# A change to a kernel

A Trainium2 kernel in raw Bass. Each change is traced through the code before it is run; then its result is given, and at the end why.

## The inputs

From the reference program:

~~~python
D_MODEL = 1024
BATCH = 1
SEQ = 512
DEPTH = 1
CTX_LEN = 256
GRID_W = 64
N_MIXERS = 2
EPS = 1e-6
N_MOD = 6
HG_EXPAND = 128
HG_HEADS = D_MODEL // HG_EXPAND
HG_DV = D_MODEL // HG_HEADS
HG_CHUNK = 64
N_HG_PROJ = 5
POOL_WINDOWS = (2, 4, 8, 16)
POOL_GROUPS = len(POOL_WINDOWS)
POOL_GDIM = D_MODEL // POOL_GROUPS
N_EXPERTS = 16
N_EXPERT_GROUPS = 4
EXPERTS_PER_GROUP = N_EXPERTS // N_EXPERT_GROUPS
TOP_K = 2
D_EXPERT = 256
DEPTH_2 = 2
CHUNK = 64
N_CONV_LAYERS = (DEPTH_2 + 1) // 2
N_GDN_LAYERS = DEPTH_2 // 2
CONV_WIDTH = 3
GDN_HEADS = 8
GDN_HEAD_DIM = D_MODEL // GDN_HEADS
GDN_QK_DIM = GDN_HEADS * GDN_HEAD_DIM
GDN_V_DIM = GDN_HEADS * GDN_HEAD_DIM
GDN_CONV_WIDTH = 4
GDN_IN_DIM = 2 * GDN_QK_DIM + 2 * GDN_V_DIM + 2 * GDN_HEADS
N_GROUPS = 8
EXPERTS_PER_GROUP_2 = 8
N_EXPERTS_2 = N_GROUPS * EXPERTS_PER_GROUP_2
D_EXPERT_2 = D_MODEL // 4
D_SHARED = D_MODEL // 2
MOE_BLOCK = 128
NORM_EPS = 1e-6
_drawn_inputs = setup_inputs
def setup_inputs(seed=0):
    out = dict(first_inputs(seed))
    for name, value in second_inputs(seed + 1).items():
        if name != "x":
            out[name + "_2"] = value
    return out
def setup_inputs(seed=0):
    import zlib
    import numpy as np
    out = dict(_drawn_inputs(seed))
    spreads = {}
    factors = {'ctx': 27.267,
     'c_ctx': 6.793,
     'hg_lb_bwd': 2.975,
     'gdn_norm_w_2': 14.11,
     'moe_group_b_2': 5.052,
     'moe_expert_b_2': 5.57,
     'hg_lb_fwd': 4.157}
    for name, (base, spread) in spreads.items():
        noise = np.random.default_rng([zlib.crc32(name.encode()), seed]).standard_normal(out[name].shape)
        drawn = base * np.exp(spread * noise) if base else spread * noise
        out[name] = __import__('jax').numpy.asarray(drawn.astype(out[name].dtype))
    for name, factor in factors.items():
        out[name] = (out[name] * factor).astype(out[name].dtype)
    return out
~~~

## The kernel

This version passes the check below. Parts that the changes do not touch are left out, as marked.

~~~python
F = 1024
NTOK = 512
NCTX = 256
EPS = 1e-6
class Dry:
    def __getattr__(self, name):
        return lambda *a, **k: self
    def __enter__(self):
        return self
    def __exit__(self, *a):
        return False
    def __gt__(self, other):
# ... lines 13 to 18 left out
    def mark(self, *label):
        self.n += 1
        if label:
            self.marks[label] = (self.sem, self.n)
        return self.sem, 1
# ... lines 24 to 27 left out
    def wait_ge(self, *marks):
        for m in marks:
            if m is not None and m[1] > self.passed.get(m[0], 0):
                self.e.wait_ge(m[0], m[1])
                self.passed[m[0]] = m[1]
# ... lines 33 to 40 left out
    def next(self, *label):
        self.n += 1
        if label:
            self.marks[label] = (self.sem, 16 * self.n)
        return self.sem, 16
# ... lines 46 to 52 left out
        self.which, self.held, self.n = list(which), held, 0
# ... lines 54 to 56 left out
        before, self.held[i] = self.held.get(i), done
        return i, before
def program(nc, I, out):
# ... lines 60 to 75 left out
    RINGN = 8
# ... lines 77 to 83 left out
    ring = sb("ring", [128, RINGN * 2048])
# ... lines 85 to 107 left out
    def view(off, *shape):
        n = 1
        for s in shape:
            n *= s
        v = ar[:, off:off + n]
        if len(shape) == 1:
            return v
        names = "abcd"[:len(shape)]
        return v.rearrange(f"p ({' '.join(names)}) -> p {' '.join(names)}", **dict(zip(names, shape)))
# ... lines 117 to 121 left out
    state = {}
    P, V, A, G = (Line(n, sem(n + "_done"), marks) for n in ("pe", "ve", "ac", "gp"))
    S = Line("sp", None, marks)
# ... lines 125 to 130 left out
    d_over = [[sem(f"d_over{j}_{i}") for i in range(n)] for j, n in enumerate((7, 8, 8))]
    def at(*label):
        m = marks.get(label)
        if m is None and not state["dry"]:
            raise KeyError(label)
        return m
# ... lines 137 to 144 left out
    def D(name):
        return state["d"][name]
    def banks(*which):
        return Turn(which, state["banks"])
    def slots(*which):
        return Turn(which, state["slots"])
# ... lines 151 to 160 left out
        return P.e.matmul(o, l, r, start=st, stop=sp)
# ... lines 162 to 172 left out
    def tt(o, a, b, op, *label):
        V.wait_ge(V.here())
        V.e.tensor_tensor(o, a, b, op).then_inc(*V.mark(*label))
# ... lines 176 to 181 left out
    def stt(o, a, s, b, op0, op1, *label):
        V.wait_ge(V.here())
        V.e.scalar_tensor_tensor(o, a, s, b, op0, op1).then_inc(*V.mark(*label))
# ... lines 185 to 193 left out
    def gtt(o, a, b, op, *label):
        G.wait_ge(G.here())
        G.e.tensor_tensor(o, a, b, op).then_inc(*G.mark(*label))
# ... lines 197 to 202 left out
    def sel(o, i, pattern, base, cm, *label, op=ALU.is_ge, fillv=0.0):
        G.wait_ge(G.here())
        G.e.affine_select(out=o, in_=i, pattern=pattern, compare_op=op, fill=fillv,
                          base=base, channel_multiplier=cm).then_inc(*G.mark(*label))
# ... lines 207 to 211 left out
    def load(turn, src, k, done, *label, n=2048):
        slot_of[label], before = turn.take(done)
        if before:
            S.wait_ge(at(*before))
        S.e.dma_start(unit(*label, k=k, n=n), src).then_inc(*state["ring"][slot_of[label]].next("ld", *label))
# ... lines 217 to 228 left out
        hi, lo = pair(*label)
# ... lines 230 to 252 left out
    for name, src in (("gnorm", I["hg_gnorm"][0]), ("rb", I["router_b"]),
                      ("gb0", I["moe_group_b_2"][0]), ("eb0", I["moe_expert_b_2"][0]),
                      ("gb1", I["moe_group_b_2"][1]), ("eb1", I["moe_expert_b_2"][1]),
                      ("alog", I["gdn_a_log_2"][0]), ("dt", I["gdn_dt_bias_2"][0])):
# ... lines 257 to 262 left out
    m1 = mod1[:, :].rearrange("p (f v) -> p f v", v=2)
    m2 = [mod2[:, 48 * i:48 * i + 48] for i in range(2)]
    rs = small[:, 64:80]
# ... lines 266 to 306 left out
        G.e.iota(ioti, pattern=[[1, 128]], base=0, channel_multiplier=0).then_inc(*G.mark())
# ... lines 308 to 317 left out
    MODS = [(I["w_mod"][0], 0, 2, colA[:, BM:BM + 48], m1)]
# ... lines 319 to 322 left out
    def mod_pe(n):
        which = MODS[n // 24][1]
# ... lines 325 to 342 left out
    def mod_ve(g):
        _, _, nv, bias, dest = MODS[g // 6]
# ... lines 345 to 351 left out
    def first_sp():
        S.e.dma_start(xc, I["ctx"][0].rearrange("(t p) d -> p t d", p=128)).then_inc(*D("xc").next("ld", "xc"))
        S.e.dma_start(xl, I["x"][0].rearrange("(t p) d -> p t d", p=128)).then_inc(*D("xl").next("ld", "xl"))
        S.wait_ge(at("stage0"))
        for j, r, src in STAGED:
            S.e.dma_start(stage[r:r + src.shape[0], j, :], src).then_inc(*D("stage").next("ld", "stage"))
        turn = slots(*range(8))
        for n in range(8):
            mod_sp(n, turn)
        for o, src in ROWS:
            S.e.dma_start(o, src.partition_broadcast(128)).then_inc(*D("rows").next("ld", "rows"))
    def first_pe():
        turn = state["all"] = banks(0, 1, 2, 4, 5, 6, 7)
# ... lines 365 to 382 left out
    def first_ve():
# ... lines 384 to 390 left out
        V.wait_ge(at("rs"))
# ... lines 392 to 426 left out
        turn = slots(0, 1)
        turn.n = 1
# ... lines 429 to 436 left out
        turn = state["all"]
# ... lines 438 to 501 left out
    def value_gp():
# ... lines 503 to 506 left out
        for ne, c_, p in ((16, 128, 128),):
            o = y_ds[ne][ne * c_:, :]
            G.e.dma_start(o.rearrange("(t p) d -> p t d", p=p), bc(zrow[0:p].unsqueeze(1), o.shape[0] // p, F)).then_inc(*D("zero").next("zero"))
# ... lines 510 to 525 left out
    tiles = lambda a: a.rearrange("p (t c) -> p t c", c=128)
# ... lines 527 to 535 left out
    def half_sp(key, h, done):
        c0 = {"q": 0, 0: 2 * F, 1: 3 * F}[key] + 128 * h
        S.wait_ge(at(*done))
        S.e.dma_start(hraw[key], w_in[:, c0:c0 + 128].rearrange("(k p) n -> p k n", p=128)).then_inc(*D(f"z{key}" if key != "q" else "zq").next("ld", "h", key, h))
# ... lines 540 to 549 left out
        turn = slots(0, 4)
# ... lines 551 to 564 left out
        hi, lo = h2p[5]
# ... lines 566 to 581 left out
        hi, lo = h2p[7]
# ... lines 583 to 590 left out
        turn = state["body"]
# ... lines 592 to 631 left out
        for _ in proj_pe(0):
# ... lines 633 to 635 left out
        for _ in proj_pe(1):
# ... lines 637 to 732 left out
        for _ in elem_ac(0):
# ... lines 734 to 763 left out
        hi, lo = h2p[slot]
# ... lines 765 to 821 left out
        before = None
# ... lines 823 to 848 left out
        for _ in elem_ve(0):
# ... lines 850 to 902 left out
    def transposed2_ac(dst, name, ab_=None, full=None):
        for k in range(9):
# ... lines 905 to 907 left out
            if k:
                j = k - 1
                A.wait_ge(at("ps", name, j), at("ev", name, j) if full is not None else None)
# ... lines 911 to 925 left out
        hi, lo = pair(name, u)
# ... lines 927 to 956 left out
    ab_d = nc.dram_tensor("ab_d", (3, 2, F), f32, kind="Internal").ap()
    abm = [small[:, 128:144], small[:, 144:160], small[:, 224:240]]
    oT = part(6144), part(20480)
    x = view(0, 4, F)
    grow = view(27136, F)
    tmpo = view(11264, 2, 2, 256)
    W_OUT = I["hg_w_out"][0]
    def gate_sp():
        turn = slots(0, 1)
        for u in range(3):
            load2(turn, cols_of(w_in, 4 * F + 256 * u + 256), "g", u + 1)
        load2(turn, cols_of(W_OUT, 0), "wo", 0)
        S.wait_ge(at("ps", "g", 3, 1))
        S.e.dma_start(x, I["x"][0].rearrange("(t p) d -> p t d", p=128)).then_inc(*D("x").next("ld", "x"))
        turn = slots(2, 3, 0)
        for s_ in (2, 3):
            state["slots"][s_] = ("ps", "g", 3, 1)
# ... lines 974 to 982 left out
    def gate_pe():
        turn = state["all"]
        gated_half_pe(hg2, "g", 0, 1, turn, latent)
        for u in range(1, 4):
            gated_pe(hg2, "g", u, turn, latent)
            if u == 2:
                row_pe(view(10240, F), "g1row", turn)
# ... lines 990 to 1001 left out
    def gate_ve():
        V.end("hgrn")
        meet(V, "hgrn")
        for i in range(2):
            for s in range(2):
                ab(abn[i][s], colD[:, 32 * i + 16 * s:32 * i + 16 * s + 8], m2[i], 3 * s)
                tt(gts[i][s], m2[i][:, 24 * s + 16:24 * s + 24], colD[:, 32 * i + 16 * s + 8:32 * i + 16 * s + 16], ALU.mult, "gts")
# ... lines 1009 to 1061 left out
    def gate_gp():
        G.end("hgrn")
        meet(G, "hgrn")
        row_gp(m1[:, 16:24, 0], view(10240, F), "g1row", at("gts"))
        G.wait_ge(G.here())
        for i, a in enumerate((ABS1[:, 32:48], abn[0][1], abn[1][1])):
            G.e.dma_start(ab_d[i].rearrange("s (k p) -> p s k", p=128), a.rearrange("p (s k) -> p s k", k=8),
                          allow_slow_non_contiguous=True).then_inc(*D("ab_d").next("ab_d"))
        G.wait_ge(at("ab_d"))
        for i, a in enumerate(abm):
            G.e.dma_start(a.rearrange("p (s k) -> p s k", k=8), ab_d[i].rearrange("s (p k) -> p s k", p=128),
                          allow_slow_non_contiguous=True).then_inc(*D("abp").next("ld", "abp"))
    XN, H2T = view(4096, 4, F), view(8192, 8, 512)
    RT0 = 12288
    XG = [view(16384 + 1024 * i, F) for i in range(3)]
# ... lines 1077 to 1080 left out
    YB = [view(23040 + 1024 * i, F) for i in range(2)]
    YP = [second[AR0 + 23040][:, 1024 * i:1024 * i + 1024] for i in range(2)]
    WT = second[AR0 + 29184][:, :]
    GROW, DIAG = view(25088, F), view(26112, F)
    SHA = view(27136, 4, 512)
# ... lines 1086 to 1091 stand in the diff
    def norm_x(name, t):
        A.wait_ge(at("sq2", name, t))
        act(XN[:, t, :], x[:, t, :], ACT.Copy, "xn", name, t, scale=rs[:, 4 + t:5 + t])
    def norm_mixed_ve(name, t):
        V.wait_ge(at("sq2", name, t))
        ts(XN[:, t, :].rearrange("q (k p) -> q k p", k=8), x[:, t, :].rearrange("q (p k) -> q k p", k=8), rs[:, 4 + t:5 + t], None, ALU.mult, None, "xn", name, t)
# ... lines 1098 to 1107 stand in the diff
                first(i)
            if i:
                second(i - 1)
    def tiles_ac(name, first, after):
        for i in range(6):
            if i < 4:
# ... lines 1114 to 1120 stand in the diff
        square(x[:, t, :], 4 + t, "sq2", name, t)
    def norm1_ac():
        for t in range(4):
            A.wait_ge(at("x1", t))
# ... lines 1125 to 1144 left out
    def rows_ve(name, u):
        for p in range(2):
            V.wait_ge(at("ps", name, u, p))
            tt(XN[:, 2 * p:2 * p + 2, 256 * u:256 * u + 256], two(bank(name, u, p)), bc(GROW[:, 256 * u:256 * u + 256].unsqueeze(1), 2, 256), ALU.mult, "rows", name, u, p)
# ... lines 1149 to 1154 left out
    def add_rows_ve(proj, name, m):
        for t in range(4):
            V.wait_ge(at("ps", proj, "t", t))
            tt(XN[:, t, 512:1024], bank(proj, "t", t), GROW[:, 512:1024], ALU.mult, "rows", proj, "t", t)
# ... lines 1159 to 1163 left out
            red(rs[:, t:t + 1], ssq[:, t, 0:3], ALU.add, "ssq", name, t)
            V.wait_ge(at("sq", name, t))
            stt(x[:, t, :], XN[:, t, :], rs[:, t:t + 1], x[:, t, :], ALU.mult, ALU.add, "x", name, t)
# ... lines 1167 to 1170 left out
    def add_rows_ac(proj, name, m):
        for t in range(4):
# ... lines 1173 to 1177 left out
            rsqrt(rs[:, t:t + 1], F, "sq", name, t)
            again_ac(name, t)
        for t in range(1, 4):
            h2T_ac(m, t)
    class Moe:
        def __init__(self, i, before, NE, ab_, weights, shared, gate_col, router):
            self.i, self.before, self.NE, self.ab, self.weights, self.shared = i, before, NE, ab_, weights, shared
# ... lines 1185 to 1187 left out
            self.NS, self.NV = NE // self.G_, self.NOV // self.G_
            self.NB = self.NS + self.NV
            self.NP = self.NS + (0 if i else 2)
# ... lines 1191 to 1196 left out
            tmp, NB, NOV = self.tmp, self.NB, self.NOV
# ... lines 1198 to 1203 left out
            self.es, self.o1, self.c1 = (tmp(4, eg) for _ in range(3))
# ... lines 1205 to 1210 left out
            self.nov, self.ove, self.ovs, self.cn = (tmp(NE) for _ in range(4))
            self.pp, self.ee, self.oo, self.bb, self.ff, self.hh, self.rr, self.uu = (tmp(4, 2) for _ in range(8))
            if i == 0:
                self.yi = tmp(4, 2).bitcast(i32)
            else:
                self.tokf, self.ws = tmp(NB, 4), tmp(NB)
            self.tz, self.idx = tmp(NB), tmp(NB).bitcast(i32)
            self.ei, self.eii, self.nvi = tmp(NOV), tmp(NOV).bitcast(i32), tmp(1).bitcast(i32)
            self.ybuf = [view(o + 1024 * j, F) for o, k in ((16384, 4), (14336, 2), (29768, 2)) for j in range(k)]
# ... lines 1220 to 1222 left out
            self.after = ("ps", {"h": "wo", "c": "co", "g": "go"}[before], 3, 1)
# ... lines 1224 to 1231 left out
    MO = [Moe(0, "h", 16, abm[0], (I["moe_w_gate"][0], I["moe_w_up"][0], I["moe_w_down"][0]), None, m1[:, 40:48, 0], [I["router_w"]])]
# ... lines 1233 to 1236 left out
    def maybe(line, cond, body, *arrivals):
        n0, passed, a0 = line.n, dict(line.passed), [a.n for a in arrivals]
        with line.e.If(cond):
            body()
        with line.e.Else():
            line.skip(n0)
            for a, b in zip(arrivals, a0):
                a.skip(line.e, b)
        line.passed = passed
# ... lines 1246 to 1248 left out
    def overflow(m, line, count, body, *arrivals):
        def rest(j):
            body(m.NS + j)
            if j + 1 < m.NV:
                maybe(line, count > m.G_ * (j + 1), lambda: rest(j + 1), *arrivals)
        j0 = m.NP - m.NS
        maybe(line, count > m.G_ * j0, lambda: rest(j0), *arrivals)
    def router_sp(m):
        if m.i:
            S.wait_ge(at("ps", "L", m.i - 1))
        c = 0
        for src in m.router:
            n = src.shape[1]
            S.e.dma_start(m.wr[:, :, c:c + n], src.rearrange("(p k) n -> p k n", p=128), allow_slow_non_contiguous=True).then_inc(*D(f"router{m.i}").next("router", m.i))
            c += n
    def moe_load(m, turn, n, ws, hs_=None):
        if n >= m.NS:
            extra_load(m, turn, n, ws)
            return
        for w in ws:
            for h in hs_ or range(m.G_):
                load(turn, m.weights[w][m.G_ * n + h].rearrange("(p k) n -> p k n", p=128), (8, 8, 2)[w], done_with(m, n, w), "m", m.i, n, w, h)
    def extra_load(m, turn, n, ws):
        S.wait_ge(at("ei", m.i))
        for w in ws:
            src = None
            if not state["dry"]:
                e = S.e.value_load(m.eii[0:1, n - m.NS:n - m.NS + 1], min_val=0, max_val=m.NE - 1)
                src = m.weights[w][bass.ds(e, 1)].rearrange("a (p k) n -> p (a k) n", p=128)
            load(turn, src, (8, 8, 2)[w], done_with(m, n, w), "m", m.i, n, w, 0)
# ... lines 1279 to 1297 stand in the diff
    def side_steps(n):
        return SIDE[n] if n < len(SIDE) else 0
    def piece_sp(m, q):
        p, w, h = q // 4, q // 2 % 2, q % 2
        src = m.shared[w][:, 256 * p:256 * p + 256].rearrange("(p h k) n -> p h k n", h=2, k=4)[:, h]
        load(slots(15 + h), src, 4, ("ps", "sh", m.i, p, w, h), "sh", m.i, p, w, h, n=1024)
    def shared_down_sp(m, j):
        load(slots((11, 8)[j]), m.shared[2][256 * j:256 * j + 256, :].rearrange("(k p) n -> p k n", p=128), 2, ("ps", "sd", m.i, 3, 1), "sd", m.i, j)
    def expert_sp(m, turn, n, w, h):
        load(turn, m.weights[w][m.G_ * n + h].rearrange("(p k) n -> p k n", p=128), 8, done_with(m, n, w), "m", m.i, n, w, h)
    def begin_sp(m, turn):
        free = ("ps", "cv", 11, 1) if m.i == 1 else ("ps", "rc", 7, 1)
        state["slots"].update({12: free, 13: free, 14: ("sq2", m.before, 3), 15: m.after, 16: m.after, 9: None, 10: None})
        expert_sp(m, slots(12), 0, 0, 0)
        expert_sp(m, slots(13), 0, 0, 1)
# ... lines 1313 to 1318 left out
        S.wait_ge(at("xn_d", m.i), at("ps", "h2T", m.i, 3, 1))
        expert_sp(m, slots(9), 1, 0, 2)
        expert_sp(m, slots(10), 1, 0, 3)
        expert_sp(m, slots(14), 1, 1, 0)
# ... lines 1323 to 1326 left out
    def moe_sp(m, turn):
        if m.shared:
# ... lines 1329 to 1332 left out
        for n in range(m.NP):
            if m.shared and 2 <= n <= 5:
                piece_sp(m, n + 2)
            if m.shared and n in (6, 8):
                if n == 6:
                    state["slots"][11] = ("tokf2", m.i)
                else:
                    state["slots"][8] = ("ps", "sh", m.i, 1, 1, 1)
                shared_down_sp(m, n // 8)
            if n:
                moe_load(m, turn, n - 1, (2,))
            if 0 < n < m.NP - 1:
                moe_load(m, turn, n + 1, (0, 1))
            if n == 4 and m.i < 2:
                router_sp(MO[m.i + 1])
# ... lines 1348 to 1354 stand in the diff
    def turn_pe(m, n):
        turn = state["units"]
        ba, bb = take(turn, "ta", m.i, n), take(turn, "tb", m.i, n)
# ... lines 1358 to 1362 left out
        turn = state["units"]
# ... lines 1364 to 1374 left out
    def hidden_pe(m, n):
        b = take(state["units"], "hid", m.i, n)
        P.wait_ge(at("ev", "gu", m.i, n, 1))
        for f in range(2):
            i = tr(b[:, f * 128:(f + 1) * 128], AA[n % 2][:, f * 128:(f + 1) * 128])
        i.then_inc(*P.mark("ps", "hid", m.i, n))
    def down_pe(m, n):
        turn = state["units"]
        b2 = take(turn, "down", m.i, n, 0), take(turn, "down", m.i, n, 1)
        P.wait_ge(at("ev", "hid", m.i, n), *(at("ld", "m", m.i, n, 2, h) for h in range(m.G_)))
        us = [unit("m", m.i, n, 2, h, k=2) for h in range(m.G_)]
        for f, b in enumerate(b2):
# ... lines 1387 to 1393 stand in the diff
            for f in range(2):
                b = take(state["units"], "cm", m.i, n, t, f)
                for j in range(2):
                    i = mm(b, WT[:, 128 * t:128 * t + 128], YP[j][:, 512 * f:512 * f + 512], j == 0, j == 1)
                i.then_inc(*P.mark("ps", "cm", m.i, n, t, f))
    def shared_pe(m):
        turn = state["side"]
# ... lines 1401 to 1413 left out
        for t in range(4):
            for n in range(2):
                b = take(turn, "sd", m.i, t, n)
                P.wait_ge(at("ld", "sd", m.i, 0), at("ld", "sd", m.i, 1), at("ev", "sh", m.i, 1, 1, 1))
                for k in range(4):
                    i = mm(b, SHA[:, k, t * 128:(t + 1) * 128], unit("sd", m.i, k // 2, k=2)[:, k % 2, n * 512:(n + 1) * 512], k == 0, k == 3)
                i.then_inc(*P.mark("ps", "sd", m.i, t, n))
# ... lines 1421 to 1458 left out
    def tokens_pe(m, name, n0, n1):
        b = take(state["units"], name, m.i, done=({"tok": "idx", "tok2": "idx2"}[name] if m.i == 0 else {"tok": "tokf", "tok2": "tokf2"}[name], m.i))
        o = b[0:m.R, 0:n1 - n0]
        op3, _, obp, obt = one_hots(m, n1 - n0)
# ... lines 1463 to 1474 left out
    def moe_pe(m):
        some, state["units"], state["side"] = banks(*range(7)), *((banks(*range(5), 7), banks(5, 6)) if m.shared else (banks(*range(6)), banks(6, 7)))
        take(banks(7), "L", m.i)
        for t in range(4):
            b2 = take(some, "h2T", m.i, t, 0), take(some, "h2T", m.i, t, 1)
            P.wait_ge(at("xn", m.before, t))
            for k in range(8):
                i = tr(b2[k // 4][:, (k % 4) * 128:(k % 4) * 128 + 128], XN[:, t, k * 128:(k + 1) * 128])
# ... lines 1483 to 1487 left out
        more = shared_pe(m) if m.shared else iter(())
        next(more, None)
        positions_pe(m)
        next(more, None)
        tokens_pe(m, "tok", 0, m.NS)
        for _ in range(2):
            next(more, None)
        if m.i == 0:
            row_pe(DIAG, ("row", m.i), state["side"])
        turn_pe(m, 0)
        for n in range(m.NP):
            early = int(n > 0 and side_steps(n) > 0)
            gate_up_pe(m, n, more if early else None)
            for _ in range(side_steps(n) - early):
                next(more, None)
            if m.shared and n == 0:
                shares_pe(m, "share", m.NS)
            if n:
                hidden_pe(m, n - 1)
            if m.shared is None and n + 1 < m.NP:
                turn_pe(m, n + 1)
            if n:
# ... lines 1510 to 1515 stand in the diff
                tokens_pe(m, "tok2", m.NS, m.NB)
                if m.shared:
                    shares_pe(m, "share2", m.NV)
            if n == m.row_at:
                row_pe(DIAG, ("row", m.i), state["side"])
# ... lines 1521 to 1540 stand in the diff
        for k in range(4):
            ts(XGT[i][:, k, :], b[:, k * 128:(k + 1) * 128], m.ab[:, k:k + 1], m.ab[:, 8 + k:9 + k], ALU.mult, ALU.add, "ev", "ta", m.i, n)
    def gate_up_ve(m, n):
        V.wait_ge(at("ps", "gu", m.i, n, 1), at("ev", "gu", m.i, n, 0), at("ps", "hid", m.i, n - 2) if n > 1 else None)
        tt(AA[n % 2].rearrange("s (k p) -> s k p", k=2), SG[n % 2].rearrange("s (p k) -> s k p", k=2),
           bank("gu", m.i, n, 1)[:, 0:256].rearrange("s (p k) -> s k p", k=2), ALU.mult, "ev", "gu", m.i, n, 1)
    def hidden_ve(m, n):
        V.wait_ge(at("ps", "hid", m.i, n), at("ps", "down", m.i, n - 2) if n > 1 else None)
        cp(AT[n % 2], bank("hid", m.i, n)[:, 0:256].rearrange("p (f s) -> p f s", s=128), "ev", "hid", m.i, n)
# ... lines 1550 to 1556 stand in the diff
        V.wait_ge(at("ps", "down", m.i, n), at("y", m.i, n - 2) if n > 1 else at("ev", ("row", m.i), 1))
        for f in range(2):
            c = slice(512 * f, 512 * f + 512)
            tt(YB[n % 2][:, c], bank("down", m.i, n, f), GROW[:, c], ALU.mult, "ev", "down", m.i, n, f)
# ... lines 1561 to 1568 stand in the diff
                if n:
                    tt(o, b, o, ALU.add, "ev", "cm", m.i, n, t, f)
                else:
                    cp(o, b, "ev", "cm", m.i, n, t, f)
    def shared_ve(m):
# ... lines 1574 to 1581 left out
        for t in range(4):
            for n in range(2):
                o = XN[:, t, n * 512:(n + 1) * 512]
                V.wait_ge(at("ps", "sd", m.i, t, n))
                stt(o, bank("sd", m.i, t, n), m.sgate[:, t:t + 1], o, ALU.mult, ALU.add, "ev", "sd", m.i, t, n)
                yield
    def steps(n):
        for _ in range(n):
            yield
    BIG = 1024.0
    def first_max(a, n, g, oh, mx, cand, mn=None, label=()):
        red(mx, a, ALU.max)
        tt(cand, a, bc(mx.unsqueeze(2), g, n), ALU.is_ge)
        stt(cand, cand, -BIG, bc(iota[:, 0:n].unsqueeze(1), g, n), ALU.mult, ALU.add)
        mn = RTY[:, 0:g] if mn is None else mn
# ... lines 1597 to 1608 left out
        hi = m.hh.bitcast(i32)
# ... lines 1610 to 1616 left out
    def unit_hots(m, n0, n1, *label):
        n = n1 - n0
        _, oba, obp, obt = one_hots(m, n)
# ... lines 1620 to 1628 left out
    def index_ve(m, name, n0, n1, label):
# ... lines 1630 to 1632 left out
        stt(m.idx[0:m.R, n0:n1], b, -1.0, m.tz[0:m.R, n0:n1], ALU.add, ALU.add, label, m.i)
        if m.shared:
            stt(m.tz[:, n0:n1], b, -1.0, m.tz[:, n0:n1], ALU.add, ALU.add, {"idx": "tokf", "idx2": "tokf2"}[label], m.i)
# ... lines 1636 to 1647 left out
    def route_ve(m):
# ... lines 1649 to 1651 left out
        if m.i == 0:
# ... lines 1653 to 1661 left out
            stt(m.elm, m.elm, -1e30, m.el, ALU.mult, ALU.add)
# ... lines 1663 to 1674 left out
        stt(m.es, m.o1, -2e30, m.es, ALU.mult, ALU.add)
# ... lines 1676 to 1684 left out
        unit_hots(m, 0, m.NS)
# ... lines 1686 to 1694 left out
        stt(m.rr, m.bb, 1000.0, m.pp, ALU.mult, ALU.add)
        row_hots(m, "ohtok", m.i)
        index_ve(m, "tok", 0, m.NS, "idx")
    def gates_of_ve(m, step):
# ... lines 1699 to 1707 left out
        elif step == 0:
# ... lines 1709 to 1721 left out
    def more_places_ve(m, step):
        NE, NTH, NOV = m.NE, m.NTH, m.NOV
# ... lines 1724 to 1736 left out
        elif step == 1:
# ... lines 1738 to 1741 left out
            stt(pp, bb, -float(m.C), pp, ALU.mult, ALU.add)
            ts(ff, bb, 1.0, None, ALU.min, None)
            stt(oo, bb, float(NE - 1), oo, ALU.add, ALU.add)
# ... lines 1745 to 1747 left out
            if m.i == 0:
                stt(m.yi, ee, float(m.C), pp, ALU.mult, ALU.add, "yi", m.i)
            unit_of(m)
            unit_hots(m, m.NS, m.NB)
            cp(m.rr, pp)
            row_hots(m, "ohtok2", m.i)
            if m.shared:
                shares_ve(m, "share2", m.NV)
        elif step == 2:
            big = RTX[:, 0:NOV * NE].rearrange("p (j e) -> p j e", e=NE)
            V.wait_ge(at("ps", "tok2", m.i))
            if m.shared:
                share_ve(m, "share2", m.NS, m.NB)
# ... lines 1761 to 1764 left out
            index_ve(m, "tok2", m.NS, m.NB, "idx2")
            if m.shared:
                columns_ve(m, m.NS, m.NB)
# ... lines 1768 to 1770 left out
    def moe_ve(m):
# ... lines 1772 to 1774 left out
        more = shared_ve(m) if m.shared else iter(())
        turn_ve(m, 0)
        gates_of_ve(m, 1)
        if m.shared:
            shares_ve(m, "share", m.NS)
            columns_ve(m, 0, m.NS)
            where_ve(m, 0)
            for _ in range(4):
                next(more)
        for n in range(m.NP):
            gate_up_ve(m, n)
            for _ in range(side_steps(n)):
                next(more, None)
            if m.shared and n == 0:
                share_ve(m, "share", 0, m.NS)
            if n:
                hidden_ve(m, n - 1)
            if m.shared is None and n + 1 < m.NP:
                turn_ve(m, n + 1)
            if n:
# ... lines 1795 to 1825 stand in the diff
            stt(x[:, t, :], m.ybuf[2 * t + 1], m.w12[:, t, 1:2], XN[:, t, :], ALU.mult, ALU.add, "mix", m.i, t)
# ... lines 1827 to 1840 stand in the diff
        for k in range(4, 8):
            act(XGT[i][:, k, :], b[:, (k - 4) * 128:(k - 3) * 128], ACT.Identity, "ev", "tb", m.i, n, scale=m.ab[:, k:k + 1], bias=m.ab[:, 8 + k:9 + k])
    def gate_up_ac(m, n):
        A.wait_ge(at("ps", "gu", m.i, n, 0), at("ev", "gu", m.i, n - 2, 1) if n > 1 else None)
        act(SG[n % 2], bank("gu", m.i, n, 0)[:, 0:256], ACT.Silu, "ev", "gu", m.i, n, 0)
# ... lines 1846 to 1852 stand in the diff
        A.e.dma_start(m.y_d[128 * n:128 * n + 128, :], YB[n % 2]).then_inc(*D(f"y{n % 2}").next("y", m.i, n))
    def shared_ac(m):
        for p in range(2):
            for j in range(8):
# ... lines 1857 to 1861 left out
    def h2T_ac(m, t):
        A.wait_ge(at("xn", m.before, t))
        A.e.dma_start(xn_d[128 * t:128 * t + 128, :], XN[:, t, :]).then_inc(*D(f"xn_d{m.i}").next("xn_d", m.i))
        A.wait_ge(at("ps", "h2T", m.i, t, 1))
        act(H2T[:, 4:8, t * 128:(t + 1) * 128], bank("h2T", m.i, t, 1).rearrange("p (k s) -> p k s", s=128), ACT.Copy, "ev", "h2T", m.i, t, 1)
    def moe_ac(m):
# ... lines 1868 to 1879 left out
        more = shared_ac(m) if m.shared else iter(())
        if m.i == 0:
            row_ac(GROW, ("row", m.i))
        turn_ac(m, 0)
        for n in range(m.NP):
            gate_up_ac(m, n)
            for _ in range(4 * (n == 0) + side_steps(n)):
                next(more, None)
            if n == m.NP - 1:
                for _ in more:
                    pass
                tables()
            if m.shared is None and n + 1 < m.NP:
# ... lines 1893 to 1895 left out
            if m.shared and n + 1 < m.NP:
                turn_ac(m, n + 1)
            if n == m.row_at:
                row_ac(GROW, ("row", m.i))
            if n == 6 and m.i == 0:
                row_ac(FROW, "frow")
        count = count_of(m, A)
        down_ac(m, m.NP - 1)
# ... lines 1904 to 1907 left out
            down_ac(m, n)
        overflow(m, A, count, one, D("y0"), D("y1"))
        name = f"m{m.i}"
# ... lines 1911 to 1920 stand in the diff
        G.e.indirect_dma_start(
            out=XG[n % 3][0:m.G_ * m.C], out_offset=None, in_=xn_d,
            in_offset=bass.IndirectOffsetOnAxis(ap=m.idx[0:m.G_ * m.C, n:n + 1], axis=0),
            bounds_check=NTOK - 1, oob_is_err=False).then_inc(*d.next("xg", m.i, n))
    def moe_gp(m):
        G.wait_ge(at(*m.after))
# ... lines 1927 to 1929 left out
        if m.i == 0:
            G.wait_ge(at("sq2", m.before, 3))
            row_gp(m.gate_col, DIAG, ("row", m.i))
        for n in range(m.NP):
            gather_gp(m, n)
            if n == 5 and m.shared:
                G.wait_ge(at("sq2", m.before, 3), at("ps", "gu", m.i, 1, 1))
                row_gp(m.gate_col, DIAG, ("row", m.i))
            if n == 6 and m.i == 0:
                row_gp(colD[:, 64:72], DIAG, "frow", at("ps", ("row", m.i), 1))
        count = count_of(m, G)
# ... lines 1941 to 1946 stand in the diff
            G.e.indirect_dma_start(
                out=m.ybuf[i], out_offset=None, in_=m.y_d, in_offset=bass.IndirectOffsetOnAxis(ap=m.yi[:, i // 2, i % 2:i % 2 + 1], axis=0),
                bounds_check=m.NY - 1, oob_is_err=False).then_inc(*state["comb"][i].next("comb", m.i, i))
# ... lines 1950 to 1957 left out
    def weights_of(ws, mine):
        for n, w in enumerate(ws):
            if n + 1 < len(ws):
                mine(ws[n + 1])
# ... lines 1962 to 1965 left out
    def conv_sp():
        turn = slots(0, 1, 2, 3)
        for n, (p, s) in enumerate(TODO):
            load2(turn, cols_of(wc, F * s + 256 * p), "cv", n)
        for u in range(4):
            load2(turn, cols_of(I["conv_out_w_2"][0], 256 * u), "co", u)
        state["slots"].update({s: ("ps", "co", 3, 1) for s in (4, 5, 6, 7)})
    def conv_pe():
        turn = state["all"]
        transposed2_pe(XN, "c0", turn, "m0")
# ... lines 1976 to 1992 left out
    def conv_ve():
        low("cv", 0)
        transposed2_ve(hc2, "c0", abn[0][0], H2T)
        for n in weights_of(CVS, lambda w: low(*w)):
# ... lines 1997 to 1999 left out
            for f in range(2):
                ft = 2 * p + f
                b, u, y = bank("cv", n, f), U[f], YT[:, ft, :]
                if s == 2:
# ... lines 2004 to 2006 left out
                    stt(y[:, 1:512], u[:, 0:511], cw(1, ft), y[:, 1:512], ALU.mult, ALU.add)
                    stt(y[:, 2:512], u[:, 0:510], cw(0, ft), y[:, 2:512], ALU.mult, ALU.add)
                elif s == 0:
# ... lines 2010 to 2023 left out
    def conv_ac():
        A.wait_ge(at("ps", "down", 0, MO[0].NB - 1))
# ... lines 2026 to 2028 left out
        for n in weights_of(CVS, lambda w: high(last_of(w), *w)):
# ... lines 2030 to 2032 left out
            for f in range(2):
# ... lines 2034 to 2037 left out
                elif s == 0:
                    A.wait_ge(at("ev", "cv", n, f))
                    act(y2[0][:, ft, :], YT[:, ft, :], ACT.Copy, "hi", "y2", ft)
            if n == 1:
                row_ac(GROW, "c0row")
# ... lines 2043 to 2047 left out
    def conv_gp():
        row_gp(gts[0][0], DIAG, "c0row", at("xn", "m0", 3))
# ... lines 2050 to 2070 left out
    tl, rtl = Place(ar, 30720, 32256), Place(ring, 3 * 2048, 8 * 2048)
# ... lines 2072 to 2074 left out
    beta, gg, g1 = (tl(4, 8) for _ in range(3))
    gcP, gkP, beP, egP = (tl(8, 4) for _ in range(4))
    ea = tl(8)
    decs = tl(8, 8)
    Ts = [[[rtl(512) for _ in range(3)] for _ in range(2)],
# ... lines 2080 to 2083 left out
    DS, P4, P2, NT, NN, XX, XQ, DC = (rtl(8, 64) for _ in range(8))
# ... lines 2085 to 2093 left out
    graw = [ring[:, 1024 * i:1024 * i + 1024].rearrange("p (k n) -> p k n", k=8) for i in range(2)]
# ... lines 2095 to 2098 left out
    def gates_first_pe():
        turn = state["all"]
        transposed2_pe(XN, "hG", turn, "m1")
# ... lines 2102 to 2112 left out
        turn = state["all"]
# ... lines 2114 to 2122 left out
        for x_, (m, src) in enumerate(((mf, gg), (b64, gg), (ident, beta))):
# ... lines 2124 to 2129 left out
    def gates_first_ve():
        V.wait_ge(at("ps", "cm", 1, MO[1].NB - 1, 3, 1), at("passed", 1), V.here())
# ... lines 2132 to 2165 left out
    def gates_first_ac():
        A.wait_ge(at("x", "m1", 3))
        A.e.dma_start(x_d.rearrange("(t p) d -> p t d", p=128), x).then_inc(*D("x_d").next("x_d"))
# ... lines 2169 to 2191 left out
        for _ in range(12):
# ... lines 2193 to 2195 left out
        for _ in range(8):
            next(N, None)
            next(U)
        for _ in N:
# ... lines 2200 to 2209 left out
        for _ in U:
            pass
    def heads_sp():
        for j, (s, h) in enumerate(GW):
            S.wait_ge(at("lo", "gw", j - 2) if j > 1 else at(*state["slots"][0]))
            c0 = F * s + 128 * h
            S.e.dma_start(graw[j % 2], wi[:, c0:c0 + 128].rearrange("(k p) n -> p k n", p=128)).then_inc(*D(f"z{j % 2}").next("ld", "gw", j))
# ... lines 2217 to 2260 left out
        turn, T = state["sol"], Ts[i % 2]
# ... lines 2262 to 2330 left out
        hi, lo = gparts[j % 2]
# ... lines 2332 to 2529 left out
        hi, lo = pair("go", u)
# ... lines 2531 to 2566 left out
        turn = state["all"] = banks(4, 5, 6, 7, 0, 1, 2, 3)
# ... lines 2568 to 2599 left out
    def chunks_ve():
        g2 = lambda a: a.rearrange("p (g n) -> p g n", g=2)
        j2 = lambda b: b[:, 0:256].rearrange("p (j d) -> p j d", d=128)
        for n in range(8):
# ... lines 2604 to 2607 left out
            if n < 7:
                for f in range(2):
                    V.wait_ge(at("ps", "rb", n, f), at("ps", "rc", n - 1, f) if n else None)
                    if n:
                        V.wait_ge(at("sd", n, f))
# ... lines 2613 to 2672 left out
    def gdn_sp():
        S.e.dma_start(WBA[:, :, 0:16], wi[:, 4096:4112].rearrange("(k p) n -> p k n", p=128), allow_slow_non_contiguous=True).then_inc(*D("wba").next("ld", "wba"))
# ... lines 2675 to 2679 left out
        S.wait_ge(*(at("end", "heads", o) for o in ("pe", "ve", "ac", "gp")))
        state["slots"][3] = None
        turn = slots(3, 0)
        for u in range(1, 4):
            load2(turn, cols_of(w_out, 256 * u), "go", u)
        S.wait_ge(at("lo", "oT2", 1, 3))
        S.e.dma_start(x, x_d.rearrange("(t p) d -> p t d", p=128)).then_inc(*D("x2").next("ld", "x2"))
# ... lines 2687 to 2726 left out
    def scalar(e):
# ... lines 2728 to 2739 left out
        e.wait_ge(d_sem["out"], 16 * D("out").n)
# ... lines 2741 to 2784 left out
~~~

## The check

Each version is built for the chip and then run in the instruction-level simulator with its race detector on. The run must end, and the outputs must be finite and agree with the reference within bounds. A version can fail by a data race, a semaphore race, a deadlock, NaN or inf, wrong values, a read of memory that it has not written, or a refusal by the build. The simulator fills memory that was never written with NaN and refuses most reads of bytes that still belong to an earlier tile.

## Change 1, to the kernel above

~~~diff
--- before.py
+++ after.py
@@ -1086,6 +1086,7 @@
     RTX = view(29768, 2048)
     RTY = view(31816, 64)
     FROW = view(27136, F)
+    YG = [view(16384 + 1024 * t, F) for t in range(4)]
     def square(src, c, *label):
         act(DIAG, src, ACT.Square, accum_out=rs[:, c:c + 1])
         rsqrt(rs[:, c:c + 1], F, *label)
@@ -1098,10 +1099,6 @@
     def norm_x_ve(name, t):
         V.wait_ge(at("sq2", name, t))
         ts(XN[:, t, :], x[:, t, :], rs[:, 4 + t:5 + t], None, ALU.mult, None, "xn", name, t)
-    def post_ve(name, t):
-        V.wait_ge(at("sq", name, t))
-        stt(XN[:, t, :], XN[:, t, :], rs[:, t:t + 1], GROW, ALU.mult, ALU.mult)
-        tt(x[:, t, :], x[:, t, :], XN[:, t, :], ALU.add, "x", name, t)
     def tiles_ve(first, second):
         for i in range(5):
             if i < 4:
@@ -1114,7 +1111,7 @@
                 first(i)
             if 1 <= i <= 4:
                 after(i - 1)
-            if i >= 2 and name is not None and (name == "m0" or i % 2 == 0):
+            if i >= 2:
                 norm_x(name, i - 2)
     def again_ac(name, t):
         A.wait_ge(at("x", name, t))
@@ -1279,19 +1276,23 @@
     def done_with(m, n, w):
         return ("ps", "down", m.i, n) if w == 2 else ("ps", "gu", m.i, n, w)
     def moe_load_more(m, turn, n, count):
-        ring_ = [state["ring"][i] for i in range(8)]
+        apart = {(0, 0): 8, (0, 1): 11, (1, 0): 13} if m.shared and n == m.NS else {}
+        if apart:
+            state["slots"][13] = ("ps", "sd", m.i, 3, 1)
         for w in range(3):
             for h in range(m.G_):
                 j = m.G_ * (n - m.NS) + h
                 wt, k = m.weights[w], (8, 8, 2)[w]
+                mine = slots(apart[w, h]) if (w, h) in apart else turn
+                arrive = state["ring"][mine.which[mine.n % len(mine.which)]]
                 def fetch():
                     src = None
                     if not state["dry"]:
                         e = S.e.value_load(m.eii[0:1, j:j + 1], min_val=0, max_val=m.NE - 1)
                         src = wt[bass.ds(e, 1)].rearrange("a (p k) n -> p (a k) n", p=128)
-                    load(turn, src, k, done_with(m, n, w), "m", m.i, n, w, h)
+                    load(mine, src, k, done_with(m, n, w), "m", m.i, n, w, h)
                 if h:
-                    maybe(S, count > j, fetch, *ring_)
+                    maybe(S, count > j, fetch, arrive)
                 else:
                     fetch()
     SIDE = (1, 2, 1, 2, 2, 1, 2, 1, 0, 2, 2, 2, 2)
@@ -1348,7 +1349,11 @@
         count = count_of(m, S)
         moe_load(m, turn, m.NP - 1, (2,))
         overflow(m, S, count, lambda n: moe_load_more(m, turn, n, count), *(state["ring"][i] for i in range(8)))
-        if m.shared:
+        if m.i == 2:
+            for t in range(4):
+                S.wait_ge(at("x", "m2", t))
+                S.e.dma_start(out[0, t * 128:(t + 1) * 128, :], x[:, t, :]).then_inc(*D("out").next("out"))
+        elif m.shared:
             S.wait_ge(at("ps", "cm", m.i, m.NB - 1, 3, 1))
         else:
             S.wait_ge(at("comb", m.i, 7))
@@ -1387,7 +1392,7 @@
             for k in range(2):
                 for h in range(m.G_):
                     i = mm(b[m.hs2[h], :], AT[n % 2][:, k, m.hs2[h]], us[h][:, k, f * 512:(f + 1) * 512], k == 0, k == 1)
-        i.then_inc(*P.mark("ps", "down", m.i, n))
+            i.then_inc(*P.mark(*(("ps", "down", m.i, n) if f else ("ps", "down0", m.i, n))))
     def combine_pe(m, n):
         P.wait_ge(at("W", m.i, n), at("ev", "down", m.i, n, 1))
         for t in range(4):
@@ -1510,6 +1515,8 @@
                 down_pe(m, n - 1)
             if m.shared and n + 1 < m.NP:
                 turn_pe(m, n + 1)
+            if m.shared and n == m.NP - 1:
+                hidden_pe(m, n)
             if m.shared and n:
                 combine_pe(m, n - 1)
             if n == 1:
@@ -1521,20 +1528,19 @@
             if n == 6 and m.i == 0:
                 row_pe(DIAG, "frow", state["side"])
         count = count_of(m, P)
-        hidden_pe(m, m.NP - 1)
-        for _ in more:
-            pass
+        if m.shared is None:
+            hidden_pe(m, m.NP - 1)
         down_pe(m, m.NP - 1)
-        if m.shared:
-            combine_pe(m, m.NP - 1)
         def one(n):
             turn_pe(m, n)
+            if m.shared:
+                combine_pe(m, n - 1)
             gate_up_pe(m, n)
             hidden_pe(m, n)
             down_pe(m, n)
-            if m.shared:
-                combine_pe(m, n)
         overflow(m, P, count, one)
+        if m.shared:
+            combine_pe(m, m.NB - 1)
     def turn_ve(m, n):
         i, b = n % 2, bank("ta", m.i, n)
         V.wait_ge(at("ps", "turn", m.i, n), at("ps", "gu", m.i, n - 2, 1) if n > 1 else None)
@@ -1550,7 +1556,7 @@
     def down_ve(m, n):
         if m.shared:
             for f in range(2):
-                V.wait_ge(at("ps", "down", m.i, n), at("hi", "y", m.i, n, f))
+                V.wait_ge(at("ps", "down" if f else "down0", m.i, n), at("hi", "y", m.i, n, f))
                 stt(YP[1][:, 512 * f:512 * f + 512], bank("down", m.i, n, f), m.ws[:, n:n + 1], YP[0][:, 512 * f:512 * f + 512].bitcast(f32),
                     ALU.mult, ALU.subtract, "ev", "down", m.i, n, f)
             return
@@ -1561,8 +1567,8 @@
     def where_ve(m, n):
         V.wait_ge(at("ps", "cm", m.i, n - 1, 3, 1) if n else None)
         tt(WT.rearrange("p (t s) -> p t s", s=128), bc(iota[:, :].unsqueeze(1), 4, 128), bc(m.tokf[:, n, :].unsqueeze(2), 4, 128), ALU.is_equal, "W", m.i, n)
-    def combine_ve(m, n):
-        for t in range(4):
+    def combine_ve(m, n, tiles=range(4)):
+        for t in tiles:
             for f in range(2):
                 o, b = XN[:, t, 512 * f:512 * f + 512], bank("cm", m.i, n, t, f)
                 V.wait_ge(at("ps", "cm", m.i, n, t, f))
@@ -1795,31 +1801,42 @@
                 down_ve(m, n - 1)
             if m.shared and n + 1 < m.NP:
                 turn_ve(m, n + 1)
+            if m.shared and n == m.NP - 1:
+                hidden_ve(m, n)
             if m.shared and n:
                 combine_ve(m, n - 1)
                 where_ve(m, n)
             if n < 2:
                 more_places_ve(m, n + 1)
         count = count_of(m, V)
-        hidden_ve(m, m.NP - 1)
-        for _ in more:
-            pass
+        if m.shared is None:
+            hidden_ve(m, m.NP - 1)
         down_ve(m, m.NP - 1)
-        if m.shared:
-            combine_ve(m, m.NP - 1)
         def one(n):
+            turn_ve(m, n)
             if m.shared:
+                combine_ve(m, n - 1)
                 where_ve(m, n)
-            turn_ve(m, n)
             gate_up_ve(m, n)
             hidden_ve(m, n)
             down_ve(m, n)
-            if m.shared:
-                combine_ve(m, n)
         overflow(m, V, count, one)
+        if m.shared:
+            name = f"m{m.i}"
+            def post(t):
+                V.wait_ge(at("sq", name, t), at("yg", m.i, t))
+                stt(x[:, t, :], YG[t], rs[:, t:t + 1], x[:, t, :], ALU.mult, ALU.add, "x", name, t)
+            combine_ve(m, m.NB - 1, (0, 1))
+            for t in range(4):
+                post(t)
+                if t < 2:
+                    combine_ve(m, m.NB - 1, (t + 2,))
+                if t and m.i == 1:
+                    norm_x_ve(name, t - 1)
+            if m.i == 1:
+                norm_x_ve(name, 3)
+            return
         def mix(t):
-            if m.shared:
-                return
             V.wait_ge(at("comb", m.i, 2 * t))
             stt(XN[:, t, :], m.ybuf[2 * t], m.w12[:, t, 0:1], x[:, t, :], ALU.mult, ALU.add)
             V.wait_ge(at("comb", m.i, 2 * t + 1))
@@ -1827,14 +1844,8 @@
         def final(t):
             V.wait_ge(at("sq", "m0", t))
             stt(x[:, t, :], x[:, t, :], rs[:, t:t + 1], FROW, ALU.mult, ALU.mult, "x", "m0", t)
-        V.wait_ge(at("ev", ("row", m.i), 1), at("ev", "frow", 1) if m.i == 0 else None)
-        def after(t):
-            post_ve(f"m{m.i}", t)
-            if m.i == 1 and t == 3:
-                norm_x_ve("m1", 1)
-        tiles_ve(mix, final if m.i == 0 else after)
-        if m.i == 1:
-            norm_x_ve("m1", 3)
+        V.wait_ge(at("ev", ("row", m.i), 1), at("ev", "frow", 1))
+        tiles_ve(mix, final)
     def turn_ac(m, n):
         i, b = n % 2, bank("tb", m.i, n)
         A.wait_ge(at("ps", "turn", m.i, n), at("ps", "gu", m.i, n - 2, 1) if n > 1 else None)
@@ -1846,7 +1857,7 @@
     def down_ac(m, n):
         if m.shared:
             for f in range(2):
-                A.wait_ge(at("ps", "down", m.i, n), at("ps", "cm", m.i, n - 1, 3, 1) if n else at("ev", "share", m.i), at("ev", "share2", m.i) if n >= m.NS else None)
+                A.wait_ge(at("ps", "down" if f else "down0", m.i, n), at("ps", "cm", m.i, n - 1, 3, 1) if n else at("ev", "share", m.i), at("ev", "share2", m.i) if n >= m.NS else None)
                 act(YP[0][:, 512 * f:512 * f + 512], bank("down", m.i, n, f), ACT.Copy, "hi", "y", m.i, n, f, scale=m.ws[:, n:n + 1])
             return
         A.wait_ge(at("ev", "down", m.i, n, 1))
@@ -1911,10 +1922,15 @@
         def first(t):
             A.wait_ge(at("ev", "cm", m.i, m.NB - 1, t, 1) if m.shared else at("mix", m.i, t))
             square(x[:, t, :] if m.i == 0 else XN[:, t, :], t, "sq", name, t)
-        def stored(t):
-            A.wait_ge(at("x", name, t))
-            A.e.dma_start(out[0, t * 128:(t + 1) * 128, :], x[:, t, :]).then_inc(*D("out").next("out"))
-        tiles_ac(name if m.i < 2 else None, first, (lambda t: again_ac(name, t)) if m.i < 2 else stored)
+        if m.i == 0:
+            tiles_ac(name, first, lambda t: again_ac(name, t))
+            return
+        first(0)
+        for t in range(4):
+            if t < 3:
+                first(t + 1)
+            if m.i == 1:
+                again_ac(name, t)
     def gather_gp(m, n):
         d = D(f"xg{n % 3}") if n < m.NP else state["over"][m.i][n - m.NS]
         G.wait_ge(at("idx" if n < m.NS else "idx2", m.i), at("xn_d", m.i), at("zx", m.i), at("ps", "turn", m.i, n - 3) if n > 2 else None)
@@ -1941,6 +1957,9 @@
         overflow(m, G, count, lambda n: gather_gp(m, n))
         if m.shared:
             fill(RTY[:, 0:1], 0.0, "passed", m.i)
+            for t in range(4):
+                G.wait_ge(at("ev", ("row", m.i), 1), at("ev", "cm", m.i, m.NB - 1, t, 1))
+                gtt(YG[t], XN[:, t, :], GROW, ALU.mult, "yg", m.i, t)
             return
         G.wait_ge(at("yi", m.i), at("y", m.i, m.NB - 2), at("y", m.i, m.NB - 1))
         for i in range(8):
~~~

### Trace

1. Hunks in order.
   - `YG` adds four 1024-word views at 16384..20480. `post_ve` goes.
   - `tiles_ac` normalises every tile.
   - `moe_load_more` sends three loads of the first overflow unit to slots 8, 11 and 13.
   - `moe_sp` stores `out` for m.i 2.
   - `down_pe` gains the mark `down0`.
   - PE and VE move `hidden(NP-1)` into the last trip for shared units, drop the drain of `more`, and delay each combine from that of NP-1 on by one unit.
   - `combine_ve` takes a tile list.
   - A new tail spreads over V, A and G (`gtt` into `YG`). AC loses `stored`.

2. Does `YG` overlap live data? It covers `XG[0..2]` (16384..19456) plus 19456..20480, whose owner is in left-out lines. `m.ybuf` for m.i 0 has `(16384, 4)`, the same four blocks, used only after the units. G writes `YG[t]` after `("ev","cm",NB-1,t,1)`, which follows the last combine on PE, itself issued after every turn and gate/up matmul. Readers of gathered rows are therefore done.

3. Are the `gtt` operands legal? `XN`, `GROW` and `YG` are all SBUF, so the Trainium skill's ban on GpSimd touching PSUM is not met. `GROW` is guarded by `("ev",("row",i),1)`. XN tile t is complete: V waits on its own previous completion in `tt`, so f=1 implies f=0.

4. Who overwrites XN[t] while G or A reads it? `norm_x_ve(name, t-1)` runs after `post(t-1)`, which waited for `("sq",name,t-1)` and `("yg",i,t-1)`. Both readers have finished.

5. Does the tail cycle? V: combine 0, 1; post 0; combine 2; post 1; combine 3; norm 0; post 2; norm 1; post 3; norm 2; norm 3. A: first 0, first 1, again 0, first 2, again 1, first 3, again 2, again 3. Post 1 needs sq 1, whose combine is already done. Norm 0 needs sq2 0, which needs only x 0. Post 2 needs first 2, which needs combine 2 and again 0. Post 3 needs first 3, after again 1, after x 1. No cycle. For m.i 2 there is neither `again_ac` nor a norm, consistently.

6. The store of `out`: S waits `("x","m2",t)` before each DMA. `D("out").n` becomes 4, and the closing wait is `16 * D("out").n`. The removed wait on `cm` is implied by x m2.

7. Delayed combine, overflow untaken. The last real unit is NP-1. `where_ve(NP-1)` ran in the last trip, and `down_ve/ac(NP-1)` filled YP. `combine_pe(NB-1)` waits on W and down counts that `line.skip` supplies, then uses WT and YP of NP-1. That is the owed combine, once. Overflow taken for k units: each `one(n)` combines n-1, and the tail combines the last real one. Every unit is summed once.

8. YP reuse: `down_ac(n)` waits for `("ps","cm",n-1,3,1)`. In `one(n)` PE issues `combine_pe(n-1)` before `down_pe(n)`, and in the last trip combine NP-2 comes before down NP-1. WT: `where_ve(n)` waits for cm n-1, and V's `one` body has combine before where. Closed.

9. Banks. Shared units use six banks (0..4, 7). In `one(n)`: turn takes two, cm eight, then gate/up, hid, down. The sixth cm reuses a turn bank; V runs `turn_ve` before `combine_ve`, matching. In the last trip PE takes down, hid, cm, and V evicts down, hid, cm in that order. `hidden_pe(NP-1)` needs `gate_up_ve(NP-1)`, earlier on V. No cycle.

10. `down0`: is the f=0 bank finished? The mark sits on the last f=0 matmul, and matmuls complete in program order. The f=1 matmuls write another bank, so an eviction of f=0 does not collide.

11. Does the removed drain leave side work undone? `SIDE` sums to 20 over 13 trips; PE and V each make four calls before. That gives 24. `shared_ac` has 2 × 8 = 16 steps and sd has 8, also 24. V's sd yield follows its `stt`, so the 24th call finishes it. Loads for h up to 3 give `G_` 4, so NP = 64/4 = 16, covering 13. The PE yields are in left-out lines, but the totals agree.

12. Slots 8, 11, 13: are they free? The first two hold `sd` weights with done label `("ps","sd",i,3,1)`, and 13 is given that label, so S waits for all shared work. Slot 13's bytes are left out; it takes 2048 words in `begin_sp`. Next owners follow the final cm on PE, after these weights were read.

13. Semaphore counts of those slots. `maybe` restores only its `arrivals`. The outer `overflow` still passes `state["ring"][i] for i in range(8)`. Slots 8 and 13 load unconditionally inside that branch; slot 11 has an inner `maybe`, also inside. If m.i 1 had count 0, python's `n` for slots 8, 11 and 13 would run one ahead of hardware, and m.i 2's load of slot 13 would be awaited 16 too high: a hang. Is the branch taken? `count > 0` is the test, since `NP == NS` for shared. Capacity per expert is 128/4 = 32, against an average of 512·2/64 = 16. The inputs scale `moe_group_b_2` by 5.052 and `moe_expert_b_2` by 5.57, skewing routing. Several experts above 32 tokens are very likely, so the outer branch runs and all increments arrive. In m.i 2 an untaken branch has no later user. With count 1, slot 11 is made up by its own `arrive`.

14. Inside the branch, `arrive` is chosen before `take` from `which[n % len]`; `take` itself is left out but the fields match. Narrowing from all rings to one is right, since `fetch` makes one load.

15. After m.i 1, S waits only for the last cm, then `gdn_sp` loads `WBA`, whose address is left out; YG now lives past that point. V and A touch the region only after `post` or x m1 3. No printed line puts `WBA` in 16384..20480.

16. `tiles_ac` now serves m0, where the old condition already held for all tiles. The `frow` wait stays for m0.

17. Weighing: the one structural defect, the missing outer arrivals for slots 8, 11 and 13, bites only when layer 1 has no overflow, which these inputs make unlikely. The riskiest new access is G's write of `YG` with V's read, closed by `at("yg", m.i, t)`. The forecast is a pass, with a hang as the main alternative.

Verdict before the run: it passes the check (chance of passing: 70 in 100).

### Result

The version deadlocked.

~~~text
DeadlockException: Deadlock detected!
simulate(): machine quiescent with 5 timeline(s) still parked — deadlock:
  Core 0: PE waits for SP, SP waits for PE.
  The program has branches, so an instruction said to be still to come may never run.
  Core 0: PE is stuck at I-18269 (EventSemaphore, just before kernel.py:161): d_more5 (Sem117) is 32 and must be >= 48. SP I-3498 (DMACopy, kernel.py:216) would add 16, but comes 225 instructions after I-3157, where SP is stuck.
  Core 0: SP is stuck at I-3157 (DMACopy, kernel.py:216): pe_done (Sem100) is 1071 and must be >= 1072. PE I-18301 (Matmult, kernel.py:161) would add 1, but comes 32 instructions after I-18269, where PE is stuck; 361 more instructions would add to it.
  Core 0: PL is stuck at I-28822 (RegisterMove, just before kernel.py:1937): pe_done (Sem100) is 1071 and must be >= 1075. PE I-18301 (Matmult, kernel.py:161) would add 1, but comes 32 instructions after I-18269, where PE is stuck; 361 more instructions would add to it.
  Core 0: DVE is stuck at I-26764 (EventSemaphore, just before kernel.py:175): pe_done (Sem100) is 1071 and must be >= 1073. PE I-18301 (Matmult, kernel.py:161) would add 1, but comes 32 instructions after I-18269, where PE is stuck; 361 more instructions would add to it.
  Core 0: ACT is stuck at I-32283 (EventSemaphore, just before kernel.py:170): pe_done (Sem100) is 1071 and must be >= 1072. PE I-18301 (Matmult, kernel.py:161) would add 1, but comes 32 instructions after I-18269, where PE is stuck; 361 more instructions would add to it.
~~~

## Trying a fix

Step 13 found it: `d_more5`, likely slot 13's semaphore, holds 32 where PE needs 48. Layer 1's overflow was evidently untaken. SP, needing `pe_done` 1072, waits behind PE. The repair must pass slots 8, 11 and 13 to the outer `overflow` as arrivals; the skip belongs there.

~~~diff
--- before.py
+++ after.py
@@ -1349,5 +1349,5 @@
         count = count_of(m, S)
         moe_load(m, turn, m.NP - 1, (2,))
-        overflow(m, S, count, lambda n: moe_load_more(m, turn, n, count), *(state["ring"][i] for i in range(8)))
+        overflow(m, S, count, lambda n: moe_load_more(m, turn, n, count), *(state["ring"][i] for i in (*range(8), *((8, 11, 13) if m.shared else ()))))
         if m.i == 2:
             for t in range(4):
~~~

With the branch untaken, `maybe` now makes up 16 on each of the three semaphores, so PE's 48 is reached. The nested branches for later units see unchanged counts on these three. The new increments follow PE's waits on the earlier loads, likely through the last ring waits of SP, so a semaphore race is unlikely. Layer 1 ran through its new tail; layer 2's tail and its overflow with `YG` are still unproven. Chance of passing: 80 in 100.

The patched version passed the check.

The pass confirms the missing outer arrivals as the fault; the patched version was not run on a chip. The patch cures it: `Else` now makes up all three semaphores, and the change loses no part. That `d_more5` is slot 13's, and that SP's ring waits put the new increments after PE's, were guesses at left-out lines. The patch changes only what an untaken branch adds, so the hang and the pass together show that layer 1 did not take it. Whether layer 2 took it was not shown, so its overflow with `YG` stays unproven.

## Why change 1 failed

The rule that decides the case is in the kernel's code: `next` counts a load at build time, and the `Else` of `maybe` makes up only the arrivals that it was given. In this kernel, whose thresholds are fixed at build time, both outcomes of a branch must leave each semaphore at the same count if a wait that runs after either outcome counts it. Before the change these loads used `turn`, and the arrivals given were those of slots 0 to 7; the line that sets the slots of `turn` is left out. A chip routed the same way should hang too (not run).

The trace in hindsight. Step 13 had the mechanism and the right semaphore: "python's `n` for slots 8, 11 and 13 would run one ahead of hardware". It then closed it with "Several experts above 32 tokens are very likely, so the outer branch runs". No printed line gives the routing counts, and the message fits a branch that was not taken in layer 1. The check needed no routing estimate. `line.e.If(cond)` admits either path, and with `NP` equal to `NS` the outer test is `count > 0`. Step 17 kept that mistaken estimate and forecast a pass.

Step 9 is incomplete: with six banks and two taken by the turn, the fifth `cm` tile already reuses the first turn bank, which V evicts, and the sixth reuses the second, which `turn_ac` evicts. V's order covers only the first of these; of the overflow body on A only the last line is printed. No run showed a fault there.

To carry over. When loads inside a runtime branch move to other slots, compare every semaphore they increment with the arrivals that the enclosing `maybe` makes up, for both outcomes. Do not excuse a missing one by guessing which way the data sends the branch.
